# A change to a kernel

A Trainium2 kernel in Tile for eight cores. Each change is traced through the code before it is run; then its result is given, and at the end why.

## The inputs

From the reference program:

~~~python
D_MODEL = 2048
BATCH = 1
SEQ = 256
DEPTH = 1
PLE_DIM = 256
CONV_WIDTH = D_MODEL // 2
CONV_K = 3
HG_DK = 128
HG_DV = 128
HG_HEADS = (D_MODEL // 2) // HG_DV
CHUNK = 32
D_FF = ((8 * D_MODEL // 3 + 127) // 128) * 128
LN_EPS = 1e-5
RMS_EPS = 1e-6
ALPHA = (2.0 * DEPTH) ** 0.25
BETA = (8.0 * DEPTH) ** -0.25
MIX_SIZES = (CONV_WIDTH,) * 3 + (HG_HEADS * HG_DK,) * 2 + (HG_HEADS * HG_DV,) * 2 + (D_MODEL,) * 2
MIX_COLS = sum(MIX_SIZES)
kernel_name = "hybrid_conv_hgrn2_macaron_deepnorm"
_drawn_inputs = setup_float32
def setup_float32(seed: int = 0) -> dict:
    key = jax.random.key(0)
    ks = jax.random.split(key, 18)
    nrm = lambda k, shape, scale: jax.random.normal(k, shape, jnp.float32) * scale
    L = DEPTH
    return {
        "x": nrm(ks[0], (BATCH, SEQ, D_MODEL), 1.0),
        "p": nrm(ks[1], (L, BATCH, SEQ, PLE_DIM), 1.0),
        "ln_g": 1.0 + nrm(ks[2], (L, 4, D_MODEL), 0.02),
        "ln_b": nrm(ks[3], (L, 4, D_MODEL), 0.02),
        "ffn1_w_in": nrm(ks[4], (L, D_MODEL, 2 * D_FF), D_MODEL ** -0.5),
        "ffn1_w_out": nrm(ks[5], (L, D_FF, D_MODEL), BETA * D_FF ** -0.5),
        "mix_w_in": nrm(ks[6], (L, D_MODEL, MIX_COLS), D_MODEL ** -0.5),
        "conv_w": nrm(ks[7], (L, CONV_K, CONV_WIDTH), CONV_K ** -0.5),
        "hg_lower_bound": nrm(ks[8], (L + 1, HG_HEADS * HG_DK), 0.1),
        "hg_norm_w": 1.0 + nrm(ks[9], (L, HG_DV), 0.02),
        "branch_w_conv": nrm(ks[10], (L, CONV_WIDTH, D_MODEL), BETA * CONV_WIDTH ** -0.5),
        "branch_w_hgrn": nrm(ks[11], (L, HG_HEADS * HG_DV, D_MODEL), BETA * (HG_HEADS * HG_DV) ** -0.5),
        "mix_w_out": nrm(ks[12], (L, D_MODEL, D_MODEL), BETA * D_MODEL ** -0.5),
        "ffn2_w_in": nrm(ks[13], (L, D_MODEL, 2 * D_FF), D_MODEL ** -0.5),
        "ffn2_w_out": nrm(ks[14], (L, D_FF, D_MODEL), BETA * D_FF ** -0.5),
        "ple_w_gate": nrm(ks[15], (L, D_MODEL, D_MODEL), D_MODEL ** -0.5),
        "ple_w_proj": nrm(ks[16], (L, PLE_DIM, D_MODEL), BETA * PLE_DIM ** -0.5),
    }
def setup_float32(seed=0):
    import zlib
    import numpy as np
    out = dict(_drawn_inputs(seed))
    spreads = {}
    factors = {'hg_lower_bound': 8.0, 'hg_norm_w': 8.0}
    for name, (base, spread) in spreads.items():
        noise = np.random.default_rng([zlib.crc32(name.encode()), seed]).standard_normal(out[name].shape)
        drawn = base * np.exp(spread * noise) if base else spread * noise
        out[name] = __import__('jax').numpy.asarray(drawn.astype(out[name].dtype))
    for name, factor in factors.items():
        out[name] = (out[name] * factor).astype(out[name].dtype)
    return out
def setup_inputs():
    return {k: jnp.asarray(v).astype(jnp.bfloat16) for k, v in setup_float32(0).items()}
~~~

## The kernel

This version passes the check below.

~~~python
import numpy as np
import ml_dtypes
from concourse import mybir
import concourse.bass as bass
from concourse.kernels.custom_comms import mesh
S8 = ("core_a", "core_b", "hbm")
RG = [list(range(8))]
BF = mybir.dt.bfloat16
I32 = mybir.dt.int32
F32 = mybir.dt.float32
ACT = mybir.ActivationFunctionType
ALU = mybir.AluOpType
AX = mybir.AxisListType.X
ET = mybir.EngineType
ALPHA = 2.0 ** 0.25
LN_EPS = 1e-5
RMS_EPS = 1e-6
FF = 688
KT = [128, 128, 128, 128, 128, 48]
def input_shard_spec():
    return {
        "ffn1_w_out": (None, S8, None),
        "ffn2_w_out": (None, S8, None),
        "conv_w": (None, None, S8),
        "hg_lower_bound": (None, S8),
        "branch_w_conv": (None, None, S8),
        "branch_w_hgrn": (None, None, S8),
        "mix_w_out": (None, S8, None),
        "ple_w_gate": (None, None, S8),
        "ple_w_proj": (None, None, S8),
    }
def _levels():
    s = np.arange(128)[:, None]
    t = np.arange(128)[None, :]
    out = np.full((128, 128), -1.0, np.float32)
    for l in range(7):
        m = 64 >> l
        out[(s // (2 * m) == t // (2 * m)) & ((s // m) % 2 == 0) & ((t // m) % 2 == 1)] = l
    out[s == t] = 7
    return out
def kernel(tc, ins, outs):
    nc = tc.nc
    PE, V, A, G, SP = nc.tensor, nc.vector, nc.scalar, nc.gpsimd, nc.sync
    pid = nc.sync.partition_id()
    pidv = nc.vector.partition_id()
    sync_dep = mybir.DependencyInfo(mybir.DependencyClass.Sync, mybir.DependencyReason.DATA)
    levels_np = _levels().astype(ml_dtypes.bfloat16)
    ident_np = np.eye(128, dtype=np.float32).astype(ml_dtypes.bfloat16)
    levels_d = nc.inline_tensor(levels_np, name="gla_levels")
    ident_d = nc.inline_tensor(ident_np, name="ident_tbl")
    with tc.sbuf_pool(name="wts", bufs=1) as wp, tc.sbuf_pool(name="acts", bufs=1) as ap, \
            tc.sbuf_pool(name="work", bufs=2) as wk, tc.sbuf_pool(name="work1", bufs=1) as w1, \
            tc.psum_pool(name="ps", bufs=1) as pp, \
            tc.manual_schedule(engines={ET.PE, ET.DVE, ET.Activation, ET.Pool, ET.SP}):
        def bank(n, dt=F32):
            return pp.tile([128, 512 if dt == F32 else 1024], dt, name=f"bank{n}", tag=f"bank{n}")
        issued = []
        window = [1600000]
        def wload(out, in_, nbytes):
            i = SP.dma_start(out=out, in_=in_)
            acc = 0
            for prev, n in reversed(issued):
                acc += n
                if acc + nbytes > window[0]:
                    tc.add_manual_dep(i.ins, prev.ins.name, sync_dep, reason="load window")
                    break
            issued.append((i, nbytes))
        x_d = ins["x"][0]
        xraw = [ap.tile([128, 2048], BF, name=f"xraw{h}", tag=f"xraw{h}") for h in range(2)]
        for c in range(2):
            wload(xraw[0][:, c * 1024:(c + 1) * 1024], x_d[0:128, c * 1024:(c + 1) * 1024], 128 * 2048)
        ident = ap.tile([128, 128], BF, name="ident")
        A.dma_start(out=ident[:], in_=ident_d[:, :])
        onesr = ap.tile([128, 128], BF, name="onesr")
        V.memset(onesr[:], 1.0 / 128.0)
        wins = [wp.tile([128, 1408], BF, name=f"win{k}") for k in range(16)]
        for t in wins:
            V.memset(t[:, 1392:1408], 0.0)
        wtail = wp.tile([128, 2048], BF, name="wtail")
        V.memset(wtail[:], 0.0)
        hTs = [ap.tile([128, 6, 128], BF, name=f"hT{h}") for h in range(2)]
        for t in hTs:
            V.memset(t[64:128, 5, :], 0.0)
        masks = ap.tile([128, 8, 128], BF, name="masks")
        lev = wk.tile([128, 128], BF, name="lev", tag="SX")
        A.dma_start(out=lev[:], in_=levels_d[:, :])
        for l in range(8):
            G.tensor_scalar(masks[:, l, :], lev[:], float(l), None, op0=ALU.is_equal)
        raws = [ap.tile([64, 128], BF, name=f"raw_{key}") for key in ("ln_g", "ln_b")]
        craw = ap.tile([6, 128], BF, name="craw")
        praw = ap.tile([128, 2, 256], BF, name="praw")
        def load_small():
            for key, raw in zip(("ln_g", "ln_b"), raws):
                wload(raw[:], ins[key][0].rearrange("l (j p) -> (l j) p", p=128), 20000)
            wload(craw[0:3, :], ins["conv_w"][0], 10000)
            wload(craw[3:5, :], ins["hg_lower_bound"][:, :], 10000)
            wload(craw[5:6, :], ins["hg_norm_w"][:, :], 10000)
        def load_small2():
            wload(praw[:], ins["p"][0, 0].rearrange("(h t) c -> t h c", h=2), 128 * 1024)
        def load_ffn(n, otags):
            w_in = ins[f"ffn{n}_w_in"][0]
            w_out = ins[f"ffn{n}_w_out"][0]
            wout = []
            for k in range(16):
                t = wins[k]
                if n == 2:
                    window[0] = 730000
                if n == 1 and k == 2:
                    wload(xraw[1][:], x_d[128:256, :], 128 * 4096)
                wload(t[:, 0:704], w_in[k * 128:(k + 1) * 128, bass.ds(pid * FF, 704)], 128 * 1408)
                wload(t[:, 704:1392], w_in[k * 128:(k + 1) * 128, 5504:11008][:, bass.ds(pid * FF, FF)], 128 * 1376)
            if n == 2:
                window[0] = 800000
            for k in range(6):
                t = wtail if k == 5 else wp.tile([128, 2048], BF, name=f"wout{n}_{k}", tag=otags[k])
                if n == 1 and k == 2:
                    load_small()
                for c in range(1 if k == 5 else 2):
                    w = 2048 if k == 5 else 1024
                    wload(t[:KT[k], c * w:(c + 1) * w], w_out[k * 128:k * 128 + KT[k], c * w:(c + 1) * w], KT[k] * w * 2)
                wout.append(t)
            return wins, wout
        def load_mix():
            w = ins["mix_w_in"][0]
            res = {}
            secs = w[:, 0:7168].rearrange("p (s n) -> p s n", s=7)
            for nm, lo, hi in (("hg", 3, 7), ("cv", 0, 3), ("gt", 0, 2)):
                ts = []
                for k in range(16):
                    if k % 4 == 0:
                        c = 128 * (hi - lo) if nm != "gt" else 512
                        t = wp.tile([128, 4, c], BF, name=f"mix_{nm}{k // 4}", tag=f"mix_{nm}{k // 4}")
                    if nm == "gt":
                        if k % 4 == 0:
                            for a in range(2):
                                src = w[k * 128:(k + 4) * 128, 7168 + 2048 * a:9216 + 2048 * a][:, bass.ds(pid * 256, 256)]
                                wload(t[:, :, a * 256:(a + 1) * 256], src.rearrange("(k p) b -> p k b", p=128), 256 * 1024)
                    else:
                        src = secs[k * 128:(k + 1) * 128, lo:hi, bass.ds(pid * 128, 128)]
                        wload(t[:, k % 4, :].rearrange("p (a b) -> p a b", a=hi - lo), src, 128 * c * 4)
                    ts.append(t[:, k % 4, :])
                res[nm] = ts
            return res
        def load_rows(key, nk, cols, tag):
            per = 2048 // cols
            ts = []
            for i in range((nk + per - 1) // per):
                n = min(per, nk)
                t = wp.tile([128, n, cols], BF, name=f"w_{key}{i}", tag=tag[i])
                if n > 1:
                    for c in range(0, n, n // 2):
                        r0 = (i * per + c) * 128
                        wload(t[:, c:c + n // 2], ins[key][0, r0:r0 + n * 64, :].rearrange("(k p) n -> p k n", p=128), n * 64 * cols * 2)
                else:
                    for c in range(0, cols, cols // 2):
                        wload(t[:, 0, c:c + cols // 2], ins[key][0, i * 128:(i + 1) * 128, c:c + cols // 2], 64 * cols * 2)
                ts += [t[:, k, :] for k in range(n)]
            return ts
        def mm(dst, lhsT, rhs, start, stop):
            PE.matmul(dst, lhsT, rhs, start=start, stop=stop)
        def a2a(h, send, recv):
            mesh.tile_mesh_alltoall_device(tc, recv, send, replica_groups=RG, stream=f"s{h}")
        def allgather(h, dst, mine, pat="R p f -> S p R f"):
            mesh.tile_mesh_allgather_device(tc, dst, mine, pat, replica_groups=RG, stream=f"s{h}")
        def ffn_k(h, banks, k, x, ms=range(11)):
            for m in ms:
                bk = banks[m // 4]
                mm(bk[:, (m % 4) * 128:(m % 4 + 1) * 128], wins[k][:, m * 128:(m + 1) * 128], x(k),
                   k == 0 and m % 4 == 0, k == 15 and m in (3, 7, 10))
        def ffn_end(h, banks, k0, x, hook=None):
            for ms in (range(0, 4), range(4, 8), range(8, 11)):
                for k in range(k0, 16):
                    ffn_k(h, banks, k, x, ms)
                if ms[0] == 0 and hook is not None:
                    hook()
        def ffn_act(h, banks, hook=None):
            hT = hTs[h]
            sa = w1.tile([128, 6, 128], F32, name="sa", tag="D")
            v3 = lambda t: t.rearrange("p (a b) -> p a b", b=128)
            A.activation(sa[:, 0:4, :].rearrange("p a b -> p (a b)"), banks[0][:], ACT.Silu)
            A.activation(sa[:, 4, :], banks[1][:, 0:128], ACT.Silu)
            A.activation(sa[0:64, 5, :], banks[1][0:64, 128:256], ACT.Silu)
            V.tensor_mul(hT[0:64, 0:3, :], sa[0:64, 0:3, :], v3(banks[1][64:128, 128:512]))
            V.tensor_mul(hT[64:128, 0:2, :], sa[64:128, 0:2, :], v3(banks[1][0:64, 256:512]))
            if hook is not None:
                hook()
            V.tensor_mul(hT[0:64, 3:6, :], sa[0:64, 3:6, :], v3(banks[2][64:128, 0:384]))
            V.tensor_mul(hT[64:128, 2:5, :], sa[64:128, 2:5, :], v3(banks[2][0:64, 0:384]))
        def down_q(h, q, send, lhs, rhs, nk, engs, bn, scale=None):
            b = bank(bn)
            for k in range(nk):
                for j in range(4):
                    mm(b[:, j * 128:(j + 1) * 128], lhs(k, q * 4 + j), rhs(k), k == 0 and j == 0, k == nk - 1 and j == 3)
            dst = send[:, :, q * 4:(q + 1) * 4, :].rearrange("p s j t -> p j s t")
            src = b[:].rearrange("p (j s t) -> p j s t", j=4, s=8)
            if engs[q] == "v":
                if scale is None:
                    V.tensor_copy(dst, src)
                else:
                    V.tensor_scalar(dst, src, scale, None, op0=ALU.mult)
            else:
                A.activation(dst, src, ACT.Copy, scale=1.0 if scale is None else scale)
        def ffn_down_q(h, q, send, w, engs, bn):
            down_q(h, q, send, lambda k, j: w[1][k][:, j * 128:(j + 1) * 128], lambda k: hTs[h][:, k, :], 6, engs, bn)
        def down_pairs(send, w, bns, hook=None):
            db = [bank(n) for n in bns]
            k01, k25 = (0, 1), (2, 3, 4, 5)
            for n, (q, ks) in enumerate(((0, k01), (1, k01), (2, k01), (3, k01), (0, k25), (1, k25), (2, k25), (3, k25))):
                for k in ks:
                    for j in range(4):
                        mm(db[q][:, j * 128:(j + 1) * 128], w[1][k][:, (q * 4 + j) * 128:(q * 4 + j + 1) * 128], hTs[1][:, k, :],
                           k == 0 and j == 0, k == 5 and j == 3)
                if n == 2 and hook is not None:
                    hook()
                if 5 in ks:
                    dst = send[:, :, q * 4:(q + 1) * 4, :].rearrange("p s j t -> p j s t")
                    src = db[q][:].rearrange("p (j s t) -> p j s t", j=4, s=8)
                    if q < 3:
                        A.copy(dst, src)
                    else:
                        V.tensor_copy(dst[:, 0:2], src[:, 0:2])
                        A.copy(dst[:, 2:4], src[:, 2:4])
        recvs = [ap.tile([128, 8, 256], BF, name=f"recv{h}") for h in range(2)]
        xalls = [ap.tile([128, 8, 256], BF, name=f"xall{h}") for h in range(2)]
        yalls = [ap.tile([128, 8, 256], BF, name=f"yall{h}", tag=f"yall{h}") for h in range(0)]
        def new_send():
            return wk.tile([128, 8, 16, 16], BF, name="send", tag="send")
        def rs(h, send):
            a2a(h, send[:].rearrange("p s j t -> p s (j t)"), recvs[h][:])
        def ln_sum(h, pe=None):
            if pe is not None:
                r0 = bank(pe)[:, 0:256]
                for r in range(8):
                    mm(r0, ident[:], recvs[h][:, r, :], r == 0, r == 7)
                return r0
            rv = recvs[h][:].rearrange("p r f -> p (r f)")
            r2 = w1.tile([128, 1024], BF, name="r2", tag="r2")
            V.tensor_add(r2[:], rv[:, 0:1024], rv[:, 1024:2048])
            r1 = w1.tile([128, 512], BF, name="r1", tag="SM")
            V.tensor_add(r1[:], r2[:, 0:512], r2[:, 512:1024])
            r0 = w1.tile([128, 256], F32, name="r0")
            V.tensor_add(r0[:], r1[:, 0:256], r1[:, 256:512])
            return r0[:]
        def ln_y(r0, scale, axh):
            y = wk.tile([128, 2, 256], F32, name="y")
            V.scalar_tensor_tensor(y[:, 0, :], r0, scale, axh[:].rearrange("p j t -> p (j t)"), op0=ALU.mult, op1=ALU.add)
            return y
        def ln_stats(h, y, act=False):
            st = wk.tile([128, 2, 16], F32, name="st")
            yr = y[:].rearrange("p a (j t) -> p a t j", j=16)
            if act:
                A.activation(y[:, 1, :], y[:, 0, :], ACT.Square)
                V.tensor_reduce(st[:, 0, :], yr[:, 0], op=ALU.add, axis=AX)
                V.tensor_reduce(st[:, 1, :], yr[:, 1], op=ALU.add, axis=AX)
            else:
                V.tensor_mul(y[:, 1, :], y[:, 0, :], y[:, 0, :])
                V.tensor_reduce(st[:], yr, op=ALU.add, axis=AX)
            return st
        def ln_mm(st, bn):
            b = bank(bn)
            PE.matmul(b[:, 0:32], onesd[:], st[:].rearrange("p a t -> p (a t)"), start=True, stop=True)
            return b
        bc = lambda v: v.unsqueeze(1).to_broadcast([128, 16, 16])
        bj = lambda v: v.unsqueeze(2).to_broadcast([128, 16, 16])
        def ln_head(y, b):
            s2 = wk.tile([128, 4, 16], F32, name="s2")
            mean, v_, r_, t_ = (s2[:, i, :] for i in range(4))
            V.tensor_copy(mean, b[:, 0:16])
            V.scalar_tensor_tensor(t_, b[:, 0:16], -1.0, mean, op0=ALU.mult, op1=ALU.mult)
            V.tensor_add(v_, b[:, 16:32], t_)
            A.activation(r_, v_, ACT.Abs_reciprocal_sqrt, bias=epsl[:])
            return mean, r_
        def ln_mid(y, mr, li):
            yn = wk.tile([128, 16, 16], F32, name="yn")
            V.tensor_sub(yn[:], y[:, 0, :].rearrange("p (j t) -> p j t", j=16), bc(mr[0]))
            V.tensor_mul(yn[:], yn[:], bj(lng[:, li, :]))
            return yn
        def ln_tail(yn, mr, li):
            V.tensor_mul(yn[:], yn[:], bc(mr[1]))
            yb = wk.tile([128, 16, 16], BF, name="yb")
            dst = yb[:].rearrange("p t j -> p j t") if li == 2 else yb[:]
            V.tensor_tensor(dst, yn[:], bj(lnb[:, li, :]), op=ALU.add)
            return yb
        def ln_apply(h, y, b, li):
            mr = ln_head(y, b)
            yn = ln_mid(y, mr, li)
            return ln_tail(yn, mr, li), yn
        def ln_resid(h, yn, li):
            a = ap.tile([128, 16, 16], F32, name=f"ax{li}_{h}", tag=f"axn{h}{li % 2}")
            V.scalar_tensor_tensor(a[:], yn[:], ALPHA, bj(lnba[:, li, :]), op0=ALU.mult, op1=ALU.add)
            return a
        def ln_finish(h, y, b, li):
            yb, yn = ln_apply(h, y, b, li)
            allgather(h, xalls[h][:], yb[:].rearrange("p j t -> p (j t)"))
            return ln_resid(h, yn, li) if li < 2 else None
        xf = [lambda j, h=h: xalls[h][:, :, j * 16:(j + 1) * 16] for h in range(2)]
        ffn1 = load_ffn(1, [f"wout{k}" for k in range(5)])
        def warm(n, bn):
            b = bank(bn)
            for _ in range(n):
                PE.matmul(b[:, 0:128], onesr[:], onesr[:], start=True, stop=True)
        warm(28, 5)
        xT = [ap.tile([128, 16, 128], BF, name=f"xT{h}", tag=f"yall{h}") for h in range(2)]
        def x_transpose(h):
            for q in range(2):
                b = bank(6 + q, BF)
                for j in range(8):
                    PE.transpose(b[:, j * 128:(j + 1) * 128], xraw[h][:, (q * 8 + j) * 128:(q * 8 + j + 1) * 128], ident[:])
                dst = xT[h][:, q * 8:(q + 1) * 8, :].rearrange("p a b -> p (a b)")
                (V.tensor_copy if q == 0 else A.copy)(dst, b[:])
        x0 = [lambda j, h=h: xT[h][:, j, :] for h in range(2)]
        x_transpose(0)
        bks = [[bank(3 * h + i) for i in range(3)] for h in range(2)]
        sends = [new_send(), None]
        def down_ko(send, w, k, dbk):
            for j in range(16):
                mm(dbk[j // 4][:, (j % 4) * 128:(j % 4 + 1) * 128], w[1][k][:, j * 128:(j + 1) * 128], hTs[0][:, k, :],
                   k == 0 and j % 4 == 0, k == 5 and j % 4 == 3)
        BK = (2, 3, 5, 7, 9, 12, 14)
        for step in range(16):
            if step < 14:
                ffn_k(0, bks[0], step, x0[0])
            elif step == 14:
                ffn_end(0, bks[0], 14, x0[0])
            if step == 1:
                warm(12, 5)
                x_transpose(1)
            if step in BK:
                ffn_k(1, bks[1], BK.index(step), x0[1])
        ffn_act(0, bks[0])
        ffn_k(1, bks[1], 7, x0[1])
        dbk = [bank(n) for n in (0, 1, 2, 6)]
        for k in range(6):
            down_ko(sends[0], ffn1, k, dbk)
            if k < 3:
                ffn_k(1, bks[1], 8 + k, x0[1])
        for q in range(4):
            dst = sends[0][:, :, q * 4:(q + 1) * 4, :].rearrange("p s j t -> p j s t")
            (V.tensor_copy if q % 2 == 0 else A.copy)(dst, dbk[q][:].rearrange("p (j s t) -> p j s t", j=4, s=8))
        rs(0, sends[0])
        cst = ap.tile([128, 8], F32, name="cst")
        lng = ap.tile([128, 4, 16], F32, name="lng")
        lnb = ap.tile([128, 4, 16], F32, name="lnb")
        lnba = ap.tile([128, 4, 16], F32, name="lnba")
        lbt = ap.tile([128, 6], F32, name="lbt")
        normw = cst[:, 5:6]
        fA, fB, lbn = lbt[:, 2:3], lbt[:, 3:4], lbt[:, 4:5]
        epsr = ap.tile([128, 1], F32, name="epsr")
        V.memset(epsr[:], RMS_EPS)
        epsl = ap.tile([128, 1], F32, name="epsl")
        V.memset(epsl[:], LN_EPS)
        scr = ap.tile([128, 1], F32, name="scr")
        def act_set(fn):
            A.activation(scr[:], epsr[:], fn)
        SILU, RSQ = ACT.Silu, ACT.Abs_reciprocal_sqrt
        onesd = ap.tile([128, 128], F32, name="onesd")
        V.memset(onesd[:], 1.0 / 2048.0)
        axs = [ap.tile([128, 16, 16], F32, name=f"ax0_{h}", tag=f"axn{h}1") for h in range(2)]
        def prep_consts():
            b = bank(7, BF)
            b2 = b[:, 512:1024]
            for i, raw in enumerate(raws):
                PE.transpose(b2[:, i * 64:(i + 1) * 64], raw[:], ident[:64, :64])
            PE.transpose(b2[:, 128:134], craw[:], ident[:6, :6])
            for h in range(2):
                V.tensor_scalar(axs[h][:], xT[h][:, :, bass.ds(pidv * 16, 16)], ALPHA, None, op0=ALU.mult)
            for i, dst in enumerate((lng, lnb)):
                V.tensor_copy(dst[:].rearrange("p a b -> p (a b)"), b2[:, i * 64:(i + 1) * 64])
            V.tensor_copy(cst[:, 0:6], b2[:, 128:134])
            V.tensor_scalar(lnba[:], lnb[:], ALPHA, None, op0=ALU.mult)
            V.tensor_sub(lbt[:, 0:1], cst[:, 3:4], cst[:, 4:5])
            A.activation(lbt[:, 1:2], lbt[:, 0:1], ACT.Tanh, scale=0.5)
            V.tensor_scalar(lbt[:, 2:3], lbt[:, 1:2], 0.25, 0.75, op0=ALU.mult, op1=ALU.add)
            V.tensor_scalar(lbt[:, 3:4], lbt[:, 1:2], -0.25, 0.25, op0=ALU.mult, op1=ALU.add)
            V.tensor_scalar(lbt[:, 4:5], lbt[:, 1:2], 0.25, -0.25, op0=ALU.mult, op1=ALU.add)
        prep_consts()
        ffn_k(1, bks[1], 11, x0[1])
        ffn_end(1, bks[1], 12, x0[1])
        r0 = ln_sum(0, pe=7)
        yy = []
        def stats0():
            yy.append(ln_y(r0, 0.5, axs[0]))
            act_set(RSQ)
            yy.append(ln_stats(0, yy[0], act=True))
        ffn_act(1, bks[1], stats0)
        y0, st0 = yy
        sends[1] = new_send()
        ax1 = [None, None]
        def ln1():
            ax1[0] = ln_finish(0, y0, ln_mm(st0, 3), 0)
            act_set(SILU)
        down_pairs(sends[1], ffn1, (0, 1, 2, 6), ln1)
        rs(1, sends[1])
        window[0] = 1050000
        mixw = load_mix()
        window[0] = 900000
        bwc = load_rows("branch_w_conv", 8, 256, ["wout0"])
        bwh = load_rows("branch_w_hgrn", 8, 256, ["wout1"])
        wmo = load_rows("mix_w_out", 2, 2048, ["wout2", "wout3"])
        ffn2 = load_ffn(2, ["mix_hg0", "mix_hg1", "mix_hg2", "mix_hg3", "mix_gt0"])
        load_small2()
        wpj = load_rows("ple_w_proj", 2, 256, ["mix_cv0"])
        wg = load_rows("ple_w_gate", 16, 256, ["mix_gt2", "mix_gt3"])
        class Half:
            pass
        HS = [Half(), Half()]
        def group(nm, h, k0, k1):
            n = 3 if nm == "cv" else 4
            o = HS[h]
            if k0 == 0:
                setattr(o, nm, bank({"hg": (0, 0), "cv": (1, 7), "gt": (6, 6)}[nm][h]))
            bk = getattr(o, nm)
            for k in range(k0, k1):
                for m in range(n):
                    mm(bk[:, m * 128:(m + 1) * 128], mixw[nm][k][:, m * 128:(m + 1) * 128], xf[h](k),
                       k == 0 and m == 0, k == 15 and m == n - 1)
        def gla_act(h):
            o, b0 = HS[h], HS[h].hg
            o.suf = w1.tile([128, 128], F32, name="suf")
            o.pre = w1.tile([128, 128], F32, name="pre")
            V.memset(o.suf[:], 1.0)
            th = w1.tile([128, 128], F32, name="th")
            o.kq = wk.tile([128, 2, 128], BF, name="kq")
            A.activation(th[:], b0[:, 128:256], ACT.Tanh, scale=0.5)
            A.activation(o.pre[:], th[:], ACT.Identity, scale=fB, bias=fA)
            A.activation(o.kq[:, 1, :], b0[:, 0:128], ACT.Silu)
            A.activation(o.kq[:, 0, :], th[:], ACT.Identity, scale=lbn, bias=fB)
            o.vT = w1.tile([128, 128], BF, name="vT")
            A.copy(o.vT[:], b0[:, 256:384])
            o.sg = wk.tile([128, 128], F32, name="sg")
            A.activation(o.sg[:], b0[:, 384:512], ACT.Silu)
        def gla_levels(h, lo, hi):
            o = HS[h]
            if lo == 0:
                o.KD = wk.tile([128, 6, 128], BF, name="KD")
                o.QD = wk.tile([128, 7, 128], BF, name="QD")
                V.tensor_mul(o.QD[:, 0, :], o.pre[:], o.kq[:, 1, :])
            for l in range(lo, hi):
                m = 1 << l
                sv = o.suf[:].rearrange("p (n w) -> p n w", w=2 * m)
                pv = o.pre[:].rearrange("p (n w) -> p n w", w=2 * m)
                bcd = [128, 64 // m, m]
                if l < 6 or h == 0:
                    V.tensor_mul(sv[:, :, 0:m], sv[:, :, 0:m], pv[:, :, 2 * m - 1:2 * m].to_broadcast(bcd))
                if l < 6 or h == 1:
                    V.tensor_mul(pv[:, :, m:2 * m], pv[:, :, m:2 * m], pv[:, :, m - 1:m].to_broadcast(bcd))
                if l < 6:
                    V.tensor_mul(o.KD[:, l, :], o.suf[:], o.kq[:, 0, :])
                    V.tensor_mul(o.QD[:, l + 1, :], o.pre[:], o.kq[:, 1, :])
                else:
                    o.x = ap.tile([128, 128], BF, name=f"kx{h}")
                    V.tensor_mul(o.x[:], (o.suf, o.pre)[h][:], o.kq[:, h, :])
        def gla_v(h):
            o = HS[h]
            tb = bank((7, 0)[h], BF)
            PE.transpose(tb[:, 0:128], o.vT[:], ident[:])
            o.v = ap.tile([128, 128], BF, name=f"v{h}")
            A.copy(o.v[:], tb[:, 0:128])
        def gla_scores(h):
            o = HS[h]
            s0, s1 = bank((3, 5)[h]), bank((4, 0)[h])
            o.SM = w1.tile([128, 8, 128], BF, name="SM", tag="D")
            for l in range(8):
                sb = s0 if l < 4 else s1
                kk = o.kq[:, 0, :] if l in (6, 7) else o.KD[:, 5 - l, :]
                qq = o.kq[:, 1, :] if l == 7 else o.QD[:, 6 - l, :]
                mm(sb[:, (l % 4) * 128:(l % 4 + 1) * 128], kk, qq, True, True)
            if h == 1:
                o.ob = bank(1)
                mm(o.ob[:, 128:256], HS[0].x[:], o.x[:], True, True)
            for c, sb in ((0, s0), (1, s1)):
                sl = slice(c * 4, c * 4 + 4)
                V.tensor_mul(o.SM[:, sl, :].rearrange("p a b -> p (a b)"), sb[:], masks[:, sl, :].rearrange("p a b -> p (a b)"))
            if h == 1:
                o.SX = wk.tile([128, 128], BF, name="SX")
                A.copy(o.SX[:], o.ob[:, 128:256])
        def gla_out(h):
            o = HS[h]
            if h == 0:
                o.ob = bank(5)
            for l in range(8):
                mm(o.ob[:, 0:128], o.v[:], o.SM[:, l, :], l == 0, l == 7 and h == 0)
            if h == 1:
                mm(o.ob[:, 0:128], HS[0].v[:], o.SX[:], False, True)
            o.o2 = wk.tile([128, 128], BF, name="o2")
            A.activation(o.o2[:], o.ob[:, 0:128], ACT.Square)
            o.on = w1.tile([128, 128], F32, name="on")
            V.scalar_tensor_tensor(o.on[:], o.ob[:, 0:128], normw, o.sg[:], op0=ALU.mult, op1=ALU.mult)
        def gla_norm(h):
            o = HS[h]
            mm(o.ob[:, 256:384], onesr[:], o.o2[:], True, True)
            rs_ = w1.tile([128, 128], F32, name="rs")
            A.activation(rs_[:], o.ob[:, 256:384], ACT.Abs_reciprocal_sqrt, bias=epsr[:])
            V.tensor_mul(o.ysend[:, 1, :], o.on[:], rs_[:])
            o.yall = ap.tile([128, 8, 256], BF, name="yall", tag=f"yall{h}")
            allgather(h, o.yall[:], o.ysend[:].rearrange("p a b -> p (a b)"))
        def conv(h):
            o, b1 = HS[h], HS[h].cv
            o.ysend = wk.tile([128, 2, 128], BF, name="ysend")
            cc = w1.tile([128, 384], F32, name="cc", tag="r2")
            A.copy(cc[:], b1[:, 0:384])
            o.u = ap.tile([128, 130], F32, name=f"u{h}")
            if h == 0:
                G.memset(o.u[:, 0:2], 0.0)
            else:
                G.tensor_copy(o.u[:, 0:2], HS[0].u[:, 128:130])
            G.tensor_mul(o.u[:, 2:130], cc[:, 128:256], cc[:, 256:384])
            o.cc = cc
        def conv_taps(h):
            o, cc = HS[h], HS[h].cc
            cvt = w1.tile([128, 3, 128], F32, name="cvt", tag="SM")
            for i in range(3):
                A.activation(cvt[:, i, :], o.u[:, i:i + 128], ACT.Copy, scale=cst[:, i:i + 1])
            G.tensor_add(cvt[:, 0, :], cvt[:, 0, :], cvt[:, 1, :])
            G.tensor_add(cvt[:, 0, :], cvt[:, 0, :], cvt[:, 2, :])
            G.tensor_mul(o.ysend[:, 0, :], cvt[:, 0, :], cc[:, 0:128])
        def gates(h):
            o = HS[h]
            o.tg = wk.tile([128, 4, 128], F32, name="tg")
            A.activation(o.tg[:].rearrange("p a b -> p (a b)"), o.gt[:], ACT.Tanh, scale=0.5)
        def branch_mm(h, g):
            o = HS[h]
            bb = bank((2, (5, 0)[h])[g])
            wt = (bwc, bwh)[g]
            for jj in range(2):
                for r in range(8):
                    mm(bb[:, jj * 128:(jj + 1) * 128], wt[r][:, jj * 128:(jj + 1) * 128],
                       o.yall[:, r, g * 128:(g + 1) * 128], r == 0, r == 7)
            if g == 0:
                o.mg2 = w1.tile([128, 512], F32, name="mg2", tag="SM")
            sl = slice(g * 256, g * 256 + 256)
            V.scalar_tensor_tensor(o.mg2[:, sl], o.tg[:].rearrange("p a b -> p (a b)")[:, sl], 1.0, bb[:, 0:256], op0=ALU.add, op1=ALU.mult)
        def branch_end(h):
            o = HS[h]
            o.mg = wk.tile([128, 2, 128], BF, name="mg")
            V.tensor_add(o.mg[:].rearrange("p a b -> p (a b)"), o.mg2[:, 0:256], o.mg2[:, 256:512])
        def mixout(h, engs):
            o = HS[h]
            send = new_send()
            for q in range(4):
                down_q(h, q, send, lambda k, j: wmo[k][:, j * 128:(j + 1) * 128], lambda k: o.mg[:, k, :], 2, engs,
                       ((1, 3, 4, 2), (0, 5, 4, 1))[h][q], 0.5)
            rs(h, send)
        group("hg", 0, 0, 16)
        r1 = ln_sum(1, pe=2)
        gla_act(0)
        act_set(RSQ)
        y1 = ln_y(r1, 0.5, axs[1])
        st1 = ln_stats(1, y1)
        group("cv", 0, 0, 8)
        b1 = ln_mm(st1, 7)
        mr1 = ln_head(y1, b1)
        yn1 = ln_mid(y1, mr1, 0)
        yb1 = ln_tail(yn1, mr1, 0)
        allgather(1, xalls[1][:], yb1[:].rearrange("p j t -> p (j t)"))
        gla_levels(0, 0, 7)
        group("cv", 0, 8, 16)
        gla_v(0)
        conv(0)
        conv_taps(0)
        warm(16, 3)
        group("hg", 1, 0, 10)
        gla_scores(0)
        group("hg", 1, 10, 16)
        gla_out(0)
        group("gt", 0, 0, 3)
        gla_norm(0)
        act_set(SILU)
        gla_act(1)
        ax1[1] = ln_resid(1, yn1, 0)
        group("gt", 0, 3, 16)
        gla_v(1)
        gates(0)
        act_set(RSQ)
        gla_levels(1, 0, 3)
        branch_mm(0, 0)
        branch_mm(0, 1)
        branch_end(0)
        gla_levels(1, 3, 6)
        group("cv", 1, 0, 5)
        mixout(0, "aaaa")
        gla_levels(1, 6, 7)
        group("cv", 1, 5, 12)
        gla_scores(1)
        group("cv", 1, 12, 16)
        conv(1)
        group("gt", 1, 0, 1)
        gla_out(1)
        conv_taps(1)
        y0 = ln_y(ln_sum(0, pe=3), 1.0, ax1[0])
        st0 = ln_stats(0, y0, act=True)
        gla_norm(1)
        group("gt", 1, 1, 5)
        ax2 = [None, None]
        ax2[0] = ln_finish(0, y0, ln_mm(st0, 4), 1)
        group("gt", 1, 5, 16)
        act_set(SILU)
        gates(1)
        act_set(RSQ)
        branch_mm(1, 0)
        branch_mm(1, 1)
        branch_end(1)
        fb = ((7, 6, 3), (0, 4, 5))
        bks = [[bank(n) for n in fb[0]], None]
        mixout(1, "aaaa")
        for k in range(5):
            ffn_k(0, bks[0], k, xf[0])
        y1 = ln_y(ln_sum(1), 1.0, ax1[1])
        st1 = ln_stats(1, y1)
        for k in range(5, 9):
            ffn_k(0, bks[0], k, xf[0])
        ax2[1] = ln_finish(1, y1, ln_mm(st1, 2), 1)
        act_set(SILU)
        for k in range(9, 12):
            ffn_k(0, bks[0], k, xf[0])
        ffn_end(0, bks[0], 12, xf[0])
        ffn_act(0, bks[0])
        act_set(RSQ)
        bks[1] = [bank(n) for n in fb[1]]
        wgs = []
        for i in range(2):
            t = wp.tile([128, 8, 256], BF, name=f"wgs{i}", tag=f"wout{i}")
            for k in range(8):
                wgs.append(t[:, k, :])
        sends = [new_send(), None]
        ffn_k(1, bks[1], 0, xf[1])
        ffn_k(1, bks[1], 1, xf[1])
        dbk = [bank(n) for n in (1, 2, 7, 6)]
        kb = 2
        for k, n in enumerate((0, 0, 0, 0, 0, 0)):
            down_ko(sends[0], ffn2, k, dbk)
            for _ in range(n):
                ffn_k(1, bks[1], kb, xf[1])
                kb += 1
        for q in range(4):
            dst = sends[0][:, :, q * 4:(q + 1) * 4, :].rearrange("p s j t -> p j s t")
            (V.tensor_copy if q % 2 == 0 else A.copy)(dst, dbk[q][:].rearrange("p (j s t) -> p j s t", j=4, s=8))
        rs(0, sends[0])
        ffn_k(1, bks[1], kb, xf[1])
        kb += 1
        ax3 = [None, None]
        pT = ap.tile([128, 2, 2, 128], BF, name="pT")
        bp = bank(3, BF)
        for hh in range(2):
            for c in range(2):
                PE.transpose(bp[:, (hh * 2 + c) * 128:(hh * 2 + c + 1) * 128], praw[:, hh, c * 128:(c + 1) * 128], ident[:])
        A.copy(pT[:].rearrange("p a b c -> p (a b c)"), bp[:, 0:512])
        act_set(SILU)
        for j in range(16):
            A.activation(wgs[j], wg[j], ACT.Copy, scale=lng[:, 2, j:j + 1])
        for _ in range(2):
            ffn_k(1, bks[1], kb, xf[1])
            kb += 1
        pjs = []
        for h in range(2):
            b = bank((7, 2)[h])
            for c in range(2):
                mm(b[:, 0:256], pT[:, h, c, :], wpj[c], c == 0, c == 1)
            pj = wk.tile([128, 256], F32, name="pj")
            V.tensor_scalar(pj[:], b[:, 0:256], 0.5, None, op0=ALU.mult)
            pjs.append(pj)
        lgb = wk.tile([128, 16, 33], BF, name="lgb", tag="QD")
        G.memset(lgb[:], 0.0)
        G.tensor_copy(lgb[:, :, 0], lng[:, 2, :])
        G.tensor_copy(lgb[:, :, 32], lnb[:, 2, :])
        while kb < 8:
            ffn_k(1, bks[1], kb, xf[1])
            kb += 1
        y0 = ln_y(ln_sum(0), 0.5, ax2[0])
        st0 = ln_stats(0, y0)
        ffn_end(1, bks[1], 8, xf[1])
        ffn_act(1, bks[1])
        act_set(RSQ)
        def ln3():
            ax3[0] = ln_finish(0, y0, ln_mm(st0, 3), 2)
            act_set(SILU)
        out = outs[0][0]
        x3 = [xalls[h][:].rearrange("p r f -> p (r f)").rearrange("p (n j) -> p n j", j=16) for h in range(2)]
        fgb = ap.tile([128, 2, 256], BF, name="fgb")
        rgb = wk.tile([128, 2, 256], BF, name="rgb", tag="QD")
        rgs = wk.tile([128, 2, 256], F32, name="rgs", tag="tg")
        for i, key in enumerate(("ln_g", "ln_b")):
            wload(fgb[:, i, :], ins[key][0, 3:4, bass.ds(pid * 256, 256)].to_broadcast([128, 256]), 128 * 512)
            wload(rgb[:, i, :], ins[key][0, 2:3, bass.ds(pid * 256, 256)].to_broadcast([128, 256]), 128 * 512)
            V.tensor_scalar(rgs[:, i, :], rgb[:, i, :], ALPHA * (2.0 - i), None, op0=ALU.mult)
        def ple(h):
            b = bank((3, 7)[h])
            b2 = bank((5, 2)[h], BF)
            xr = wk.tile([128, 2, 128], BF, name="xr")
            V.tensor_copy(xr[:], x3[h][:, :, bass.ds(pidv * 2, 2)].rearrange("p n j -> p j n"))
            tp = w1.tile([128, 256], F32, name="tp", tag="SM")
            y = wk.tile([128, 2, 256], F32, name="y")
            fs = wk.tile([128, 2, 2], F32, name="fs")
            for c in range(2):
                sl = slice(c * 128, (c + 1) * 128)
                for j in range(16):
                    mm(b[:, sl], x3[h][:, :, j], wg[j][:, sl], j == 0, j == 15)
                    if j == 7:
                        PE.transpose(b2[:, sl], xr[:, c, :], ident[:])
                A.activation(tp[:, sl], b[:, sl], ACT.Tanh, scale=0.5)
                V.scalar_tensor_tensor(tp[:, sl], tp[:, sl], 1.0, pjs[h][:, sl], op0=ALU.add, op1=ALU.mult)
                V.scalar_tensor_tensor(y[:, 0, sl], b2[:, sl], ALPHA, tp[:, sl], op0=ALU.mult, op1=ALU.add, accum_out=fs[:, c, 0:1])
                A.activation(y[:, 1, sl], y[:, 0, sl], ACT.Square, accum_out=fs[:, c, 1:2])
            fr = ap.tile([128, 16, 2], F32, name=f"fr{h}")
            allgather(h, fr[:].rearrange("p (r c) a -> p r (c a)", r=8), fs[:].rearrange("p c a -> p (c a)"))
            return y, fr
        def ple_folded(h, rw, between):
            bs = (bank(7), bank(1))
            b2 = bank(2, BF)
            xr = wk.tile([128, 2, 128], BF, name="xr")
            V.tensor_copy(xr[:], x3[h][:, :, bass.ds(pidv * 2, 2)].rearrange("p n j -> p j n"))
            between()
            tp = w1.tile([128, 256], F32, name="tp", tag="SM")
            y = wk.tile([128, 2, 256], F32, name="y")
            fs = wk.tile([128, 2, 2], F32, name="fs")
            u = w1.tile([128, 256], F32, name="u3", tag="r2")
            col = wk.tile([128, 2], F32, name="col")
            dg = w1.tile([128, 8, 16], F32, name="dg", tag="D")
            srv = sr[:].rearrange("p r (a t) -> p a r t", a=3)
            A.copy(rw[0:1], srv[0:1, 0])
            A.copy(rw[32:33], srv[32:33, 2])
            for i, sc in ((0, 1.0), (1, 0.5)):
                V.scalar_tensor_tensor(dg[:], srv[:, i], sc, ident[:].rearrange("p (r t) -> p r t", r=8),
                                       op0=ALU.mult, op1=ALU.mult, accum_out=col[:, i:i + 1])
            for c in range(2):
                sl = slice(c * 128, (c + 1) * 128)
                for j in range(16):
                    mm(bs[c][:, 0:128], x3[h][:, :, j], wgs[j][:, sl], j == 0, False)
                    if j == 7:
                        PE.transpose(b2[:, sl], xr[:, c, :], ident[:])
            V.scalar_tensor_tensor(u[:], b2[:, 0:256], col[:, 0:1], rgs[:, 0, :], op0=ALU.add, op1=ALU.mult)
            V.scalar_tensor_tensor(u[:], u[:], col[:, 1:2], rgs[:, 1, :], op0=ALU.mult, op1=ALU.add)
            for c in range(2):
                sl = slice(c * 128, (c + 1) * 128)
                mm(bs[c][:, 0:128], rw[:].rearrange("p r t -> p (r t)"), crow[:, sl], False, True)
                A.activation(tp[:, sl], bs[c][:, 0:128], ACT.Tanh, scale=col[:, 1:2])
            for c in range(2):
                sl = slice(c * 128, (c + 1) * 128)
                V.scalar_tensor_tensor(tp[:, sl], tp[:, sl], 1.0, pjs[h][:, sl], op0=ALU.add, op1=ALU.mult)
                V.scalar_tensor_tensor(y[:, 0, sl], u[:, sl], 1.0, tp[:, sl], op0=ALU.mult, op1=ALU.add, accum_out=fs[:, c, 0:1])
                if c == 0:
                    A.activation(y[:, 1, sl], y[:, 0, sl], ACT.Square, accum_out=fs[:, c, 1:2])
                else:
                    last = V.scalar_tensor_tensor(y[:, 1, sl], y[:, 0, sl], 1.0, y[:, 0, sl], op0=ALU.mult, op1=ALU.mult, accum_out=fs[:, c, 1:2])
            fr = ap.tile([128, 16, 2], F32, name=f"fr{h}")
            allgather(h, fr[:].rearrange("p (r c) a -> p r (c a)", r=8), fs[:].rearrange("p c a -> p (c a)"))
            return y, fr, last
        def final_stats(fr):
            s8 = wk.tile([128, 8], F32, name="s8")
            sm, m, q, v, r = s8[:, 0:2], s8[:, 2:3], s8[:, 3:4], s8[:, 4:5], s8[:, 5:6]
            V.tensor_reduce(sm, fr[:].rearrange("p n a -> p a n"), op=ALU.add, axis=AX)
            V.scalar_tensor_tensor(q, s8[:, 0:1], -1.0, s8[:, 0:1], op0=ALU.mult, op1=ALU.mult)
            V.tensor_scalar(m, s8[:, 0:1], 1.0 / 2048.0, None, op0=ALU.mult)
            V.scalar_tensor_tensor(v, s8[:, 1:2], 2048.0, q, op0=ALU.mult, op1=ALU.add)
            A.activation(r, v, ACT.Abs_reciprocal_sqrt, scale=1.0 / 2048.0 ** 2, bias=epsl[:])
            return m, r
        falls = [None, None]
        def final(h, y, mr):
            m, r = mr
            V.scalar_tensor_tensor(y[:, 1, :], y[:, 0, :], m, fgb[:, 0, :], op0=ALU.subtract, op1=ALU.mult)
            fo = wk.tile([128, 256], BF, name="fo")
            V.scalar_tensor_tensor(fo[:], y[:, 1, :], r, fgb[:, 1, :], op0=ALU.mult, op1=ALU.add)
            fall = ap.tile([128, 2048], BF, name=f"fall{h}", tag=f"xraw{h}")
            allgather(h, fall[:].rearrange("p (r f) -> p r f", r=8), fo[:])
            falls[h] = fall
        def store(h, after=None):
            i = SP.dma_start(out=out[h * 128:(h + 1) * 128, :], in_=falls[h][:])
            if after is not None:
                tc.add_manual_dep(i.ins, after.ins.name, sync_dep, reason="small gather first")
        sends[1] = new_send()
        down_pairs(sends[1], ffn2, (7, 6, 1, 2), ln3)
        rs(1, sends[1])
        f0 = ple(0)
        r0 = bank(0)[:, 0:256]
        for r in range(6):
            mm(r0, ident[:], recvs[1][:, r, :], r == 0, r == 5)
        axr = wk.tile([128, 256], F32, name="axr", tag="pj")
        V.tensor_add(axr[:], recvs[1][:, 6, :], recvs[1][:, 7, :])
        V.scalar_tensor_tensor(axr[:], axr[:], 0.5, ax2[1][:].rearrange("p j t -> p (j t)"), op0=ALU.mult, op1=ALU.add)
        y16 = wk.tile([128, 16, 16], BF, name="yb")
        V.scalar_tensor_tensor(y16[:].rearrange("p t j -> p j t"), r0.rearrange("p (j t) -> p j t", j=16), 0.5, axr[:].rearrange("p (j t) -> p j t", j=16),
                               op0=ALU.mult, op1=ALU.add)
        allgather(1, xalls[1][:], y16[:].rearrange("p t j -> p (t j)"))
        y1 = wk.tile([128, 2, 256], F32, name="y")
        V.scalar_tensor_tensor(y1[:, 0, :], r0, 0.5, axr[:], op0=ALU.mult, op1=ALU.add)
        st1 = ln_stats(1, y1, act=True)
        act_set(RSQ)
        cb = bank(6)
        for j in range(12):
            mm(cb[0:33, 0:256], lgb[:, j, :], wg[j], j == 0, False)
        b1 = ln_mm(st1, 4)
        for j in range(12, 16):
            mm(cb[0:33, 0:256], lgb[:, j, :], wg[j], False, j == 15)
        crow = wk.tile([33, 256], BF, name="crow", tag="kq")
        rw = wk.tile([33, 8, 16], BF, name="rw", tag="kq")
        V.memset(rw[:], 0.0)
        fin0 = final_stats(f0[1])
        ns = wk.tile([128, 3, 16], F32, name="ns")
        nt = wk.tile([128, 2, 16], F32, name="nt")
        V.tensor_scalar(ns[:, 0, :], b1[:, 0:16], -1.0, None, op0=ALU.mult)
        V.scalar_tensor_tensor(nt[:, 0, :], b1[:, 0:16], 1.0, ns[:, 0, :], op0=ALU.mult, op1=ALU.mult)
        V.scalar_tensor_tensor(nt[:, 1, :], b1[:, 16:32], LN_EPS, nt[:, 0, :], op0=ALU.add, op1=ALU.add)
        A.activation(ns[:, 1, :], nt[:, 1, :], ACT.Abs_reciprocal_sqrt)
        V.scalar_tensor_tensor(ns[:, 2, :], nt[:, 1, :], 0.0, ns[:, 1, :], op0=ALU.max, op1=ALU.mult)
        sr = wk.tile([128, 8, 48], F32, name="sr", tag="KD")
        allgather(1, sr[:], ns[:].rearrange("p a t -> p (a t)"))
        A.copy(crow[:], cb[0:33, 0:256])
        act_set(SILU)
        f1 = ple_folded(1, rw, lambda: final(0, f0[0], fin0))
        act_set(RSQ)
        store(0, f1[2])
        final(1, f1[0], final_stats(f1[1]))
        store(1)
~~~

## The check

Each version is built for the chip and then run in the instruction-level simulator with its race detector on. The run must end, and the outputs must be finite and agree with the reference within bounds. A version can fail by a data race, a semaphore race, a deadlock, NaN or inf, wrong values, a read of memory that it has not written, or a refusal by the build. The simulator fills memory that was never written with NaN and refuses most reads of bytes that still belong to an earlier tile. Tile gives a tile its slot at its first write; tiles of one tag take their slots in the order in which the code first writes them, while other ready work may be reordered; a deadlock over slots is found when the kernel is built. The race detector takes semaphore waits and drains, with what follows from them, as order. Queue order serves between TensorE's matmuls and transposes, except in the row-tile case below; on another engine it does not order a compute instruction's write after an earlier compute instruction's read, whatever the distance. It also counts as data races, when nothing orders them, two engines on one PSUM bank and 32-partition quadrant, reads included; two matmuls from different row tiles of one tiling mode into one bank and quadrant; and two Pool instructions in which different Q7 cores both read or both write the same 16 partitions, the cores being counted from each operand's start partition. A wait on an engine's compute instruction covers its earlier compute instructions. Most reads of SBUF or PSUM bytes last written under another tensor's name are refused, padding included.

## Change 1, to the kernel above

~~~diff
--- before.py
+++ after.py
@@ -683,7 +683,7 @@
             wload(fgb[:, i, :], ins[key][0, 3:4, bass.ds(pid * 256, 256)].to_broadcast([128, 256]), 128 * 512)
             wload(rgb[:, i, :], ins[key][0, 2:3, bass.ds(pid * 256, 256)].to_broadcast([128, 256]), 128 * 512)
             V.tensor_scalar(rgs[:, i, :], rgb[:, i, :], ALPHA * (2.0 - i), None, op0=ALU.mult)
-        def ple(h):
+        def ple(h, hook):
             b = bank((3, 7)[h])
             b2 = bank((5, 2)[h], BF)
             xr = wk.tile([128, 2, 128], BF, name="xr")
@@ -697,13 +697,15 @@
                     mm(b[:, sl], x3[h][:, :, j], wg[j][:, sl], j == 0, j == 15)
                     if j == 7:
                         PE.transpose(b2[:, sl], xr[:, c, :], ident[:])
+                if c == 1:
+                    st = hook()
                 A.activation(tp[:, sl], b[:, sl], ACT.Tanh, scale=0.5)
                 V.scalar_tensor_tensor(tp[:, sl], tp[:, sl], 1.0, pjs[h][:, sl], op0=ALU.add, op1=ALU.mult)
                 V.scalar_tensor_tensor(y[:, 0, sl], b2[:, sl], ALPHA, tp[:, sl], op0=ALU.mult, op1=ALU.add, accum_out=fs[:, c, 0:1])
                 A.activation(y[:, 1, sl], y[:, 0, sl], ACT.Square, accum_out=fs[:, c, 1:2])
             fr = ap.tile([128, 16, 2], F32, name=f"fr{h}")
             allgather(h, fr[:].rearrange("p (r c) a -> p r (c a)", r=8), fs[:].rearrange("p c a -> p (c a)"))
-            return y, fr
+            return y, fr, st
         def ple_folded(h, rw, between):
             bs = (bank(7), bank(1))
             b2 = bank(2, BF)
@@ -770,20 +772,22 @@
         sends[1] = new_send()
         down_pairs(sends[1], ffn2, (7, 6, 1, 2), ln3)
         rs(1, sends[1])
-        f0 = ple(0)
-        r0 = bank(0)[:, 0:256]
-        for r in range(6):
-            mm(r0, ident[:], recvs[1][:, r, :], r == 0, r == 5)
-        axr = wk.tile([128, 256], F32, name="axr", tag="pj")
-        V.tensor_add(axr[:], recvs[1][:, 6, :], recvs[1][:, 7, :])
-        V.scalar_tensor_tensor(axr[:], axr[:], 0.5, ax2[1][:].rearrange("p j t -> p (j t)"), op0=ALU.mult, op1=ALU.add)
-        y16 = wk.tile([128, 16, 16], BF, name="yb")
-        V.scalar_tensor_tensor(y16[:].rearrange("p t j -> p j t"), r0.rearrange("p (j t) -> p j t", j=16), 0.5, axr[:].rearrange("p (j t) -> p j t", j=16),
-                               op0=ALU.mult, op1=ALU.add)
-        allgather(1, xalls[1][:], y16[:].rearrange("p t j -> p (t j)"))
-        y1 = wk.tile([128, 2, 256], F32, name="y")
-        V.scalar_tensor_tensor(y1[:, 0, :], r0, 0.5, axr[:], op0=ALU.mult, op1=ALU.add)
-        st1 = ln_stats(1, y1, act=True)
+        def last_sum():
+            r0 = bank(0)[:, 0:256]
+            for r in range(6):
+                mm(r0, ident[:], recvs[1][:, r, :], r == 0, r == 5)
+            axr = wk.tile([128, 256], F32, name="axr", tag="yn")
+            V.tensor_add(axr[:], recvs[1][:, 6, :], recvs[1][:, 7, :])
+            V.scalar_tensor_tensor(axr[:], axr[:], 0.5, ax2[1][:].rearrange("p j t -> p (j t)"), op0=ALU.mult, op1=ALU.add)
+            y16 = wk.tile([128, 16, 16], BF, name="yb")
+            V.scalar_tensor_tensor(y16[:].rearrange("p t j -> p j t"), r0.rearrange("p (j t) -> p j t", j=16), 0.5, axr[:].rearrange("p (j t) -> p j t", j=16),
+                                   op0=ALU.mult, op1=ALU.add)
+            allgather(1, xalls[1][:], y16[:].rearrange("p t j -> p (t j)"))
+            y1 = wk.tile([128, 2, 256], F32, name="y")
+            V.scalar_tensor_tensor(y1[:, 0, :], r0, 0.5, axr[:], op0=ALU.mult, op1=ALU.add)
+            return ln_stats(1, y1, act=True)
+        f0 = ple(0, last_sum)
+        st1 = f0[2]
         act_set(RSQ)
         cb = bank(6)
         for j in range(12):
~~~

### Trace

1. Hunks in order.
 - `def ple(h, hook)`: new argument.
 - Inside the `c` loop, after the sixteen matmuls and the transpose of trip 1: `if c == 1: st = hook()`.
 - `return y, fr, st`: a three-tuple.
 - The block from `r0 = bank(0)` to `ln_stats` becomes `last_sum()`, and `axr` moves from tag `pj` to tag `yn`. It touches bank 0, tags `yn`, `yb`, `y`, `st`, and the buffers `recvs[1]` and `xalls[1]`.
 - `f0 = ple(0, last_sum)` and `st1 = f0[2]`.

2. Names and scope. `ple` is called only once, with `h=0`. Trip `c=0` skips the hook, and trip `c=1` sets `st` before the return. `r0`, `axr`, `y16` and `y1` become locals of `last_sum`. Later lines read `st1` (in `ln_mm(st1, 4)`), `f0[0]`, `f0[1]` and `fin0`. None reads those four locals. `stats0` closes over the outer `r0`, but it ran long before. `ln3` reads the outer `y0`, which is untouched. The indices `f0[0]` and `f0[1]` still mean `y` and `fr`.

3. Does `y` (work pool, 2 slots) keep its order of first writes? The tiles in order are:
 - LN1 half 0: slot 0; LN1 half 1: slot 1.
 - LN2 half 0: slot 0; LN2 half 1: slot 1.
 - LN3 `y0`: slot 0.
 - `ple` `y`: slot 1, first written by `y[:, 0, sl]` in trip `c=0`, ahead of the hook.
 - `y1`: slot 0, in the hook.
 - `ple_folded` `y`: slot 0.

 `y1` needs LN3 `y0` released. Its last readers sit in `ln3`, called inside `down_pairs` before `ple`. The folded `y` needs one free slot: `y1`'s last accesses are in the hook, so its slot is already free, and the last accesses of `ple`'s tile are in `final(0, ...)`. `between()` issues that before the folded tile's first write. No slot cycle here.

4. Why `pj` had to go, and does `yn` fit? With `pj`, two tiles `pjs[0]` and `pjs[1]` hold both slots, and `pjs[0]` is still read in trip 1 after the hook. The diff avoids that by using `yn`. Earlier `yn` tiles are LN1 h0, LN1 h1, LN2 h0, LN2 h1 and LN3 h0, in slots 0, 1, 0, 1, 0. `axr` is the sixth and takes slot 1, held by LN2 h1. Its last reader was `ln_resid(1, yn, 1)` in `ax2[1] = ln_finish(...)`, far earlier. No `yn` follows. The size is 256 x 4 = 1024 bytes against 16 x 16 x 4 = 1024, so the slot does not grow.

5. Does `axr` read old bytes? `V.tensor_add(axr[:], ...)` writes all 256 columns under the new name. Then the in-place `scalar_tensor_tensor` reads them. That write precedes every read, and Tile orders the read after it with a semaphore.

6. Tags `yb` and `st`. `y16` follows LN3's `yb`; its slot belonged to LN2 half 1's `yb`, whose gather fed the `xalls[1]` that the FFN has already consumed. `y16` is fully written as `[p, t, j]` before the gather reads it. `st1` follows LN3 `st0`; the slot's older tenant is LN2's `st1`, read by `ln_mm(st1, 2)`. Both `y1` planes are written before the two reductions: plane 0 by VectorE, plane 1 by the Square.

7. PSUM. Trip 1's matmuls into bank 3 and the transposes into bank 5 are all issued before the hook. The hook's six matmuls go to bank 0, last held by `bks[1][0]`, which `ffn_act(1, bks[1])` read out. Bank 0 gets its own group: `r == 0` starts, `r == 5` stops, on 256 columns. Banks 3 and 5 therefore hold closed results while ScalarE and VectorE later read `b[:, 128:256]` and `b2[:, 128:256]`. Does any later tile take bank 3 or 5? `cb` takes 6, `ln_mm` takes 4, and `ple_folded` takes 7, 1 and 2. None does. TensorE's own order is exactly as before: trip 0, trip 1, six sums, `cb`.

8. Engine orders, as manual scheduling fixes them. ScalarE: tanh c0, Square c0, Square of `y1`, tanh c1, Square c1, `act_set(RSQ)`. VectorE: two ops of c0, `axr` twice, `y16`, `y1`, reduction, reduction, then the two of c1. Does a cycle form? Square of `y1` needs VectorE's `y1`, which needs bank 0 and `recvs[1]`. The second reduction needs that Square, which stands before tanh c1 on ScalarE. VectorE's c1 ops need tanh c1, which waits for nothing in VectorE past `y1`, as bank 3 is finished. Each edge points backward in program order, so the chain drains.

9. The new wait on communication. Trip 1 for half 0 now stands behind `recvs[1]` on VectorE. `rs(1, sends[1])` is issued before `ple`, and its input comes from `down_pairs`, which needs nothing from `ple(0)`. So every core can post its part.

10. Collective order. `allgather(1, xalls[1])` now precedes `allgather(0, fr)`. The streams are `s1` and `s0`, and within each the order is unchanged: `s0` has LN3's gather then `fr`; `s1` has `rs(1)`, `xalls[1]`, then `sr`. All cores run the same program. The body of `mesh` is left out. Remote writes into `xalls[1]` are still sent only after the sender's `y16`, which needs `recvs[1]` from all cores, each produced after its FFN2 reads of `xalls[1]`. `fr0` is a fresh tile, so its later gather overwrites nothing that is read.

11. Tags `SM` and `fs`. `tp` stays live across the hook in the single-slot `SM`. `last_sum` does not call `ln_sum`, so no `r1` asks for `SM`. `fs` is written by accumulators in both trips and gathered after the second, with no rival tile in the hook.

12. Values and legality. Every moved operation keeps its operands; ScalarE's Square works in SBUF, and VectorE's `y16` has only `r0` in PSUM. The arithmetic and roundings are identical.

13. Weighing. The riskiest new access is `axr` in a slot of `yn` while `pjs[0]` is still alive. It is closed by the early release after `ln_resid(1, yn, 1)`. The interleaved `y` order is closed by trip 0's write of `y[:, 0, sl]` preceding the hook. The only unseen element is the collective body under the swapped stream order. No fault is found, so the forecast is that the version passes.

Verdict before the run: it passes the check (chance of passing: 89 in 100).

### Result

The version passed the check.

## Why change 1 passed

A near version deadlocked:

~~~text
concourse.bass_interp.DeadlockException: Deadlock detected!
Tile axr_2695 (needed by I-2696, InstTensorTensor from kernel.py::780) is waiting for a slot of tag 'pj' of pool 'work' (bufs=2); all of that tag's slots are held by pj_2350, pj_2355.
If the tiles on a line above must be live at the same time, raise bufs= for their tag or give some of them another tag.
Core 0, ins I-2697, InstTensorScalarPtr from kernel.py::781 deadlocked waiting for instruction I-2696, InstTensorTensor from kernel.py::780 to complete in instruction I-2697
[cut]
~~~

From that version to this one:

~~~diff
--- before.py
+++ after.py
@@ -777,5 +777,5 @@
             for r in range(6):
                 mm(r0, ident[:], recvs[1][:, r, :], r == 0, r == 5)
-            axr = wk.tile([128, 256], F32, name="axr", tag="pj")
+            axr = wk.tile([128, 256], F32, name="axr", tag="yn")
             V.tensor_add(axr[:], recvs[1][:, 6, :], recvs[1][:, 7, :])
             V.scalar_tensor_tensor(axr[:], axr[:], 0.5, ax2[1][:].rearrange("p j t -> p (j t)"), op0=ALU.mult, op1=ALU.add)
~~~

The riskiest point is `st = hook()`, which runs between trip 1's matmuls and the line reading `pjs[h][:, sl]`. Inside the hook `axr` must get a slot while both `pj` tiles are live: `pjs[0]` is still to be read in trip 1, and `pjs[1]` in `ple_folded`. Tag `pj` has two slots (`bufs=2`).

The near version kept `tag="pj"`. Its message says `axr_2695`, needed by I-2696 (the `V.tensor_add`), waits for a slot held by `pj_2350` and `pj_2355`, likely `pjs[0]` and `pjs[1]` in creation order. The release of `pjs[0]` needs trip 1's VectorE read, which the manual schedule places after that same `V.tensor_add`. So it can never come. The message names this, and the rule that a tag's tiles share `bufs` slots decides it.

`tag="yn"` breaks the cycle. Five `yn` tiles precede `axr`: two for LN1, two for LN2 and one for LN3 half 0. All their readers are issued before `ple(0, last_sum)`, and no `yn` tile follows. In the kernel before the change, `pj` was safe because `f0 = ple(0)` finished reading `pjs[0]` before `axr` was written. Tile gives no program for the near version, so nothing of it reaches a chip.

The trace in hindsight. Step 4 decided it: `pjs[0]` "is still read in trip 1 after the hook", and the sixth `yn` tile finds released slots. The near version's message confirms the first half, and the pass confirms the second. Step 3's `y` order (LN3 `y0`, `ple`, `y1`, folded) and step 8's queue orders recount correctly. Step 10 rested on the left-out body of `mesh` for the swapped stream order. The pass settles that doubt for the simulator; on a chip it is not run.

To carry over. When a block is moved into the middle of another routine under a manual schedule, list for each tile it creates which tiles of that tag are still to be read after the new place, and compare that count with `bufs`.
